# FFN down projection: part of the low-half weight splitting moved from the vector engine to a negated copy plus an accumulating DMA, with the down loops unrolled

A Trainium2 kernel in raw Bass, reviewed for correctness before it was run.

## The reference

~~~python
import math
import jax, jax.numpy as jnp
from jax import lax
import numpy as np
D_MODEL = 2048
BATCH = 1
SEQ = 256
DEPTH = 1
CHUNK = 64
EPS = 1e-6
MIX_WIDTH = D_MODEL
RET_HEAD_DIM = 128
RET_WIDTH = MIX_WIDTH // 2
RET_HEADS = RET_WIDTH // RET_HEAD_DIM
ROPE_BASE = 10000.0
SWA_HEAD_DIM = 64
SWA_WIDTH = MIX_WIDTH - RET_WIDTH
SWA_HEADS = SWA_WIDTH // SWA_HEAD_DIM
SWA_GQA_RATIO = 8
SWA_KV_HEADS = SWA_HEADS // SWA_GQA_RATIO
SWA_WINDOW = 128
WINDOW_CHUNKS = SWA_WINDOW // CHUNK
RET_COLS = 4 * RET_WIDTH
SWA_Q_COLS = SWA_HEADS * SWA_HEAD_DIM
SWA_KV_COLS = SWA_KV_HEADS * SWA_HEAD_DIM
SWA_COLS = SWA_Q_COLS + 2 * SWA_KV_COLS
IN_COLS = RET_COLS + SWA_COLS
D_FF = ((8 * D_MODEL // 3 + 255) // 256) * 256
CONV_WIDTH = 3
NEG_INF = -1e30
kernel_name = "hybrid_retention_swa_sink_convglu"
def rms_norm(x, g):
    xf = x.astype(jnp.float32)
    y = xf * lax.rsqrt(jnp.mean(xf * xf, axis=-1, keepdims=True) + EPS)
    return (y * g.astype(jnp.float32)).astype(x.dtype)
def rotary(x, pos):
    d = x.shape[-1]
    half = d // 2
    inv_freq = ROPE_BASE ** (-jnp.arange(half, dtype=jnp.float32) / half)
    ang = pos[:, None] * inv_freq[None, :]
    cos = jnp.cos(ang)[None, :, None, :]
    sin = jnp.sin(ang)[None, :, None, :]
    xf = x.astype(jnp.float32)
    x1, x2 = xf[..., :half], xf[..., half:]
    return jnp.concatenate([x1 * cos - x2 * sin, x1 * sin + x2 * cos], axis=-1).astype(x.dtype)
def retention(q, k, v, g, gn_gain):
    B, T, H, d = q.shape
    NC = T // CHUNK
    log_gamma = jnp.log1p(-jnp.exp2(-5.0 - jnp.arange(H, dtype=jnp.float32)))
    idx = jnp.arange(CHUNK, dtype=jnp.float32)
    decay_intra = jnp.exp(log_gamma[:, None, None] * jnp.abs(idx[:, None] - idx[None, :]))
    decay_q = jnp.exp((idx[:, None] + 1.0) * log_gamma[None, :])
    decay_k = jnp.exp((CHUNK - 1.0 - idx)[:, None] * log_gamma[None, :])
    decay_chunk = jnp.exp(CHUNK * log_gamma)
    qc = q.reshape(B, NC, CHUNK, H, d)
    kc = k.reshape(B, NC, CHUNK, H, d)
    vc = v.reshape(B, NC, CHUNK, H, d)
    s = jnp.einsum('bnqhd,bnkhd->bnhqk', qc, kc) * decay_intra[None, None]
    o_intra = jnp.einsum('bnhqk,bnkhe->bnqhe', s, vc)
    def step(S, inp):
        qi, ki, vi = inp
        o = jnp.einsum('bqhd,bhde->bqhe', qi, S) * decay_q[None, :, :, None]
        S = S * decay_chunk[None, :, None, None] + jnp.einsum(
            'bkhd,bkhe->bhde', ki * decay_k[None, :, :, None], vi)
        return S, o
    S0 = jnp.zeros((B, H, d, d), jnp.float32)
    xs = (jnp.moveaxis(qc, 1, 0), jnp.moveaxis(kc, 1, 0), jnp.moveaxis(vc, 1, 0))
    _, o_inter = lax.scan(step, S0, xs)
    o = (o_intra + jnp.moveaxis(o_inter, 0, 1)).astype(jnp.float32).reshape(B, T, H, d)
    mu = jnp.mean(o, axis=-1, keepdims=True)
    var = jnp.mean(jnp.square(o - mu), axis=-1, keepdims=True)
    on = ((o - mu) * lax.rsqrt(var + EPS)).reshape(B, T, H * d) * gn_gain.astype(jnp.float32)
    return (jax.nn.silu(g.astype(jnp.float32)) * on).astype(q.dtype)
def swa_sink_attention(q, k, v, sinks):
    B, T, Hq, d = q.shape
    Hkv = k.shape[2]
    G = Hq // Hkv
    NC = T // CHUNK
    W = WINDOW_CHUNKS
    qc = q.reshape(B, NC, CHUNK, Hkv, G, d)
    kc = k.reshape(B, NC, CHUNK, Hkv, d)
    vc = v.reshape(B, NC, CHUNK, Hkv, d)
    pad = ((0, 0), (W - 1, 0), (0, 0), (0, 0), (0, 0))
    kp = jnp.pad(kc, pad)
    vp = jnp.pad(vc, pad)
    kb = jnp.concatenate([kp[:, j:j + NC] for j in range(W)], axis=2)
    vb = jnp.concatenate([vp[:, j:j + NC] for j in range(W)], axis=2)
    key_chunk = jnp.arange(NC)[:, None] - (W - 1) + (jnp.arange(W * CHUNK) // CHUNK)[None, :]
    valid = key_chunk >= 0
    s = jnp.einsum('bnqhgd,bnkhd->bhgnqk', qc, kb).astype(jnp.float32) * (d ** -0.5)
    s = jnp.where(valid[None, None, None, :, None, :], s, NEG_INF)
    sink = sinks.astype(jnp.float32).reshape(Hkv, G)[None, :, :, None, None, None]
    m = jnp.maximum(jnp.max(s, axis=-1, keepdims=True), sink)
    p = jnp.exp(s - m)
    denom = jnp.sum(p, axis=-1, keepdims=True) + jnp.exp(sink - m)
    pn = (p / denom).astype(v.dtype)
    o = jnp.einsum('bhgnqk,bnkhd->bnqhgd', pn, vb)
    return o.reshape(B, T, Hq * d)
def causal_depthwise_conv(a, w, b):
    F = a.shape[-1]
    y = lax.conv_general_dilated(
        a, w.reshape(CONV_WIDTH, 1, F).astype(a.dtype),
        window_strides=(1,), padding=[(CONV_WIDTH - 1, 0)],
        dimension_numbers=('NWC', 'WIO', 'NWC'), feature_group_count=F)
    return y + b
def setup_inputs(seed: int = 0) -> dict:
    key = jax.random.key(seed)
    ks = jax.random.split(key, 13)
    f32 = jnp.float32
    nrm = lambda k, shape: jax.random.normal(k, shape, f32)
    return {
        "x": nrm(ks[0], (BATCH, SEQ, D_MODEL)),
        "ln1": 1.0 + 0.02 * nrm(ks[1], (DEPTH, D_MODEL)),
        "w_in": nrm(ks[2], (DEPTH, D_MODEL, IN_COLS)) * D_MODEL ** -0.5,
        "b_swa": 0.02 * nrm(ks[3], (DEPTH, SWA_COLS)),
        "ret_gn": 1.0 + 0.02 * nrm(ks[4], (DEPTH, RET_WIDTH)),
        "sinks": nrm(ks[5], (DEPTH, SWA_HEADS)),
        "w_out": nrm(ks[6], (DEPTH, MIX_WIDTH, D_MODEL)) * MIX_WIDTH ** -0.5,
        "ln2": 1.0 + 0.02 * nrm(ks[7], (DEPTH, D_MODEL)),
        "w_ffn_in": nrm(ks[8], (DEPTH, D_MODEL, 2 * D_FF)) * D_MODEL ** -0.5,
        "conv_w": nrm(ks[9], (DEPTH, CONV_WIDTH, D_FF)) * CONV_WIDTH ** -0.5,
        "conv_b": 0.02 * nrm(ks[10], (DEPTH, D_FF)),
        "w_ffn_out": nrm(ks[11], (DEPTH, D_FF, D_MODEL)) * D_FF ** -0.5,
        "ln_f": 1.0 + 0.02 * nrm(ks[12], (D_MODEL,)),
    }
def reference(x, ln1, w_in, b_swa, ret_gn, sinks, w_out, ln2, w_ffn_in, conv_w, conv_b, w_ffn_out, ln_f):
    B, T, _ = x.shape
    pos = jnp.arange(T, dtype=jnp.float32)
    for l in range(DEPTH):
        h = rms_norm(x, ln1[l])
        p = h @ w_in[l]
        rq, rk, rv, rg = jnp.split(p[..., :RET_COLS], 4, axis=-1)
        sp = p[..., RET_COLS:] + b_swa[l]
        sq = sp[..., :SWA_Q_COLS]
        sk = sp[..., SWA_Q_COLS:SWA_Q_COLS + SWA_KV_COLS]
        sv = sp[..., SWA_Q_COLS + SWA_KV_COLS:]
        rq = rotary(rq.reshape(B, T, RET_HEADS, RET_HEAD_DIM), pos) * (RET_HEAD_DIM ** -0.5)
        rk = rotary(rk.reshape(B, T, RET_HEADS, RET_HEAD_DIM), pos)
        rv = rv.reshape(B, T, RET_HEADS, RET_HEAD_DIM)
        r_out = retention(rq, rk, rv, rg, ret_gn[l])
        s_out = swa_sink_attention(
            sq.reshape(B, T, SWA_HEADS, SWA_HEAD_DIM),
            sk.reshape(B, T, SWA_KV_HEADS, SWA_HEAD_DIM),
            sv.reshape(B, T, SWA_KV_HEADS, SWA_HEAD_DIM),
            sinks[l])
        mix = jnp.concatenate([r_out, s_out.astype(r_out.dtype)], axis=-1)
        x = x + mix @ w_out[l]
        h = rms_norm(x, ln2[l])
        u = h @ w_ffn_in[l]
        a, b = jnp.split(u, 2, axis=-1)
        a = causal_depthwise_conv(a, conv_w[l], conv_b[l])
        x = x + (jax.nn.gelu(a, approximate=False) * b) @ w_ffn_out[l]
    return rms_norm(x, ln_f)
_drawn_inputs = setup_inputs
def setup_inputs(seed=0):
    import zlib
    import numpy as np
    out = dict(_drawn_inputs(seed))
    spreads = {}
    factors = {'ln1': 2.961,
     'b_swa': 12.85,
     'ret_gn': 6.66,
     'sinks': 64.0,
     'ln2': 10.507,
     'conv_b': 14.99,
     'ln_f': 8.467}
    for name, (base, spread) in spreads.items():
        noise = np.random.default_rng([zlib.crc32(name.encode()), seed]).standard_normal(out[name].shape)
        drawn = base * np.exp(spread * noise) if base else spread * noise
        out[name] = __import__('jax').numpy.asarray(drawn.astype(out[name].dtype))
    for name, factor in factors.items():
        out[name] = (out[name] * factor).astype(out[name].dtype)
    return out
~~~

## The kernel before

This version passed the check below.

Parts that the change does not touch are left out, as marked.

~~~python
from contextlib import ExitStack
import numpy as np
import concourse.bass as bass
from concourse import mybir
F32 = mybir.dt.float32
F32R = mybir.dt.float32r
BF16 = mybir.dt.bfloat16
I32 = mybir.dt.int32
ALU = mybir.AluOpType
ACT = mybir.ActivationFunctionType
AX_X = mybir.AxisListType.X
P = 128
D_MODEL = 2048
SEQ = 256
TOK = SEQ // P
KT = D_MODEL // P
COLS = 512
EPS = 1e-6
CHUNK = 64
RET_HEADS = 8
RET_DIM = 128
RET_WIDTH = RET_HEADS * RET_DIM
SWA_HEADS = 16
SWA_DIM = 64
SWA_KV = 2
PAIRS = SWA_HEADS // 2
SWA_Q0 = 4 * RET_WIDTH
SWA_KV0 = SWA_Q0 + SWA_HEADS * SWA_DIM
KV_COLS = 2 * SWA_KV * SWA_DIM
KEYS1 = 192
D_FF = 5632
GROUPS = D_FF // COLS
FT = COLS // P
BLOCKS = D_MODEL // COLS
NEG = -1e30
ROOT_MAGIC = float(0x5F3759DF)
ROOT_STEPS = 9
WARM_UP = 8
RAW = 8
SPLIT = 4
KV_TILE = 0
Q_TILE = KV_TILE + 4
HEAD_TILE = Q_TILE + 16
OUT_TILE = HEAD_TILE + 8 * RET_HEADS
FFN_TILE = OUT_TILE + 8 * BLOCKS
GROUP_TILES = 16
DOWN_TILE = FFN_TILE + GROUP_TILES * GROUPS
FFT = D_FF // P
TILES = DOWN_TILE + 2 * FFT
G_RING = 8
C_LN1 = 0
C_LN2 = C_LN1 + KT
C_GN = C_LN2 + KT
C_QB = C_GN + RET_HEADS
C_CB = C_QB + PAIRS
C_W01 = C_CB + D_FF // P
C_W2 = C_W01 + 2 * (D_FF // P)
N_COLS = C_W2 + D_FF // P
COL_SETS = [(C_LN1, C_LN2), (C_LN2, C_W01), (C_W01, C_W2), (C_W2, N_COLS)]
OUT_ROWS = [(0, 1), (2, 3), (4, 5), (8, 9), (10, 12), (13, 14), (6, 11), (7, 15)]
OUT_NEEDS = [6, 6, 6, 6, 6, 6, 7, 8]
Y_PARTS0 = [slice(0, 1024), slice(1024, 2048)]
Y_PARTS1 = [slice(0, 640), slice(640, 1344), slice(1344, 2048)]
LAST_BANKS = [(2, 0), (3, 0), (2, 1), (3, 1)]
OUT_ORDER = ([(0, t) for t in range(7)] + [(1, t) for t in range(7)] + [(0, 7), (1, 7)]
             + [(b, t) for b in (2, 3) for t in range(8)])
TURN_AFTER = {17: 0, 19: 1, 26: 2}
def is_head_tile(n):
    return HEAD_TILE <= n < OUT_TILE
def landed_value(n):
    return 16 * sum(2 if is_head_tile(m) else 1 for m in range(n % RAW, n + 1, RAW))
def build(nc, x, ln1, w_in, b_swa, ret_gn, sinks, w_out, ln2, w_ffn_in, conv_w, conv_b, w_ffn_out,
          ln_f, ident_in, rope_in, mask_in, decay_in, y):
    x_v = x.rearrange("b (t p) d -> (b p) t d", p=P)
    y_v = y.rearrange("b (t p) d -> (b p) t d", p=P)
    w_in_v = w_in.rearrange("l (t p) n -> (l p) t n", p=P)
    w_head_v = w_in[:, :, 0:SWA_Q0].rearrange("l (t p) (g n) -> (l p) t g n", p=P, g=4)
    w_out_v = w_out.rearrange("l (t p) n -> (l p) t n", p=P)
    w_ffn_in_v = w_ffn_in.rearrange("l (t p) n -> (l p) t n", p=P)
    w_ffn_out_v = w_ffn_out.rearrange("l (t p) n -> (l p) t n", p=P)
    b_swa_row = b_swa.rearrange("l n -> (l n)")
    with ExitStack() as ctx:
        def sb(name, shape, dt=F32, scope=ctx):
            return scope.enter_context(nc.sbuf_tensor(name, shape, dt))
        def sem(name):
            return ctx.enter_context(nc.semaphore(name))
# ... lines 87 to 150 left out
        sums = sb("sums", [P, FT, SEQ])
        conv = sb("conv", [P, FT, SEQ])
        rstd_row = sb("rstd_row", [P, SEQ])
        rstd_wide = proj[:, 1].rearrange("p t g n -> p (t g n)")[:, 0:TOK * P].rearrange("p (t n) -> p t n", t=TOK)
        squares = proj[:, 0].rearrange("p t g n -> p (t g n)")[:, 0:COLS].rearrange("p (a n) -> p a n", a=2)
        last_squares = sums[:, 0:2, :]
        acc0, acc1, bank_s, bank_tr = (ctx.enter_context(nc.psum_tensor(name, [P, 2, COLS], F32))
                                       for name in ("acc0", "acc1", "bank_s", "bank_tr"))
        acc = [[pair[:, t, :] for t in range(TOK)] for pair in (acc0, acc1)]
        bank_s0, bank_s1, bank_t, bank_r = bank_s[:, 0, :], bank_s[:, 1, :], bank_tr[:, 0, :], bank_tr[:, 1, :]
        turn_banks = [bank_s0, bank_s1, bank_t, bank_r]
        a_banks, b_banks = (acc0, bank_s), (acc1, bank_tr)
        raw_landed = [sem(f"raw_landed{r}") for r in range(RAW)]
        hi_ready = sem("hi_ready")
        lo_ready = sem("lo_ready")
        tile_used = sem("tile_used")
        x_landed = [sem(f"x_landed{c}") for c in range(BLOCKS)]
        ln1_landed = sem("ln1_landed")
        ident_landed = sem("ident_landed")
        rows_landed = sem("rows_landed")
        bias_landed = sem("bias_landed")
        sink_landed = sem("sink_landed")
        rope_landed = sem("rope_landed")
        mask_landed = sem("mask_landed")
        decay_landed = sem("decay_landed")
# ... lines 176 to 250 left out
        last_done = sem("last_done")
        scaled = sem("scaled")
        y_by_act = sem("y_by_act")
        y_by_pool = sem("y_by_pool")
        y_by_dve = sem("y_by_dve")
        y_stored = sem("y_stored")
        block = ctx.enter_context(nc.Block())
        @block.sync
        def _(sp):
            def free_raw(n):
                if not isinstance(n, int) or n >= RAW:
                    sp.wait_ge(lo_ready, n - RAW + 1)
            def load(n, slot, source):
                free_raw(n)
                sp.dma_start(raw[:, slot, :].rearrange("p (t n) -> p t n", n=source.shape[-1]),
                             source).then_inc(raw_landed[slot], 16)
            def load_head(n, slot, head, k):
                free_raw(n)
                for q in range(2):
                    sp.dma_start(raw[:, slot, q * COLS:(q + 1) * COLS].rearrange("p (g n) -> p g n", g=4),
                                 w_head_v[:, 2 * k + q, :, bass.ds(head * RET_DIM, RET_DIM)]
                                 ).then_inc(raw_landed[slot], 16)
            def load_kv(n):
                load(n, n % RAW, w_in_v[:, 4 * n:4 * n + 4, SWA_KV0:SWA_KV0 + KV_COLS])
            def load_q(n):
                b, k = divmod(n - Q_TILE, 8)
                load(n, n % RAW, w_in_v[:, 2 * k:2 * k + 2, SWA_Q0 + b * COLS:SWA_Q0 + (b + 1) * COLS])
            def load_out(n):
                b, t = OUT_ORDER[n - OUT_TILE]
                r0, r1 = OUT_ROWS[t]
                load(n, n % RAW, w_out_v[:, r0:r1 + 1:r1 - r0, b * COLS:(b + 1) * COLS])
            def load_up(n, slot, k, first_col):
                load(n, slot, w_ffn_in_v[:, 2 * k:2 * k + 2, bass.ds(first_col, COLS)])
            def load_down(n, slot, kt, sweep):
                load(n, slot, w_ffn_out_v[:, bass.ds(kt, 1), 2 * sweep * COLS:2 * (sweep + 1) * COLS])
            def load_down_static(m):
                load_down(DOWN_TILE + m, (DOWN_TILE + m) % RAW, m % FFT, m // FFT)
            for c in range(BLOCKS):
                own = slice(c * COLS, (c + 1) * COLS)
                sp.dma_start(x_res[:, :, own], x_v[:, :, own]).then_inc(x_landed[c], 16)
                if c == 0:
                    sp.dma_start(ident[:], ident_in).then_inc(ident_landed, 16)
                load_kv(KV_TILE + c)
            for n in range(Q_TILE, RAW):
# ... lines 295 to 297 left out
            v0 = SWA_KV * SWA_DIM
            sp.wait_ge(kv_ready, TOK)
            sp.dma_start(v_shift[0:64, 0, :], kv_tok[64:128, 0, v0:]).then_inc(shift_landed, 16)
            sp.dma_start(v_shift[64:128, 0, :], kv_tok[0:64, 1, v0:]).then_inc(shift_landed, 16)
            sp.dma_start(v_shift[0:64, 1, :], kv_tok[64:128, 1, v0:]).then_inc(shift_landed, 16)
            with sp.Fori(0, RET_HEADS // 2) as i:
                for j in range(2):
# ... lines 305 to 309 left out
            for k in range(8):
                load_up(FFN_TILE + k, (FFN_TILE + k) % RAW, k, 0)
            for k in range(8):
                load_up(FFN_TILE + 8 + k, (FFN_TILE + 8 + k) % RAW, k, D_FF)
            with sp.Fori(0, GROUPS - 1) as f:
                n = FFN_TILE + GROUP_TILES
                for k in range(8):
                    load_up(f * GROUP_TILES + (n + k), (n + k) % RAW, k, f * COLS + COLS)
                for k in range(8):
                    load_up(f * GROUP_TILES + (n + 8 + k), (n + 8 + k) % RAW, k, f * COLS + (COLS + D_FF))
            for m in range(16):
                load_down_static(m)
            sp.wait_ge(tile_used, DOWN_TILE)
            sp.dma_start(lnf_row[:], ln_f.partition_broadcast(P)).then_inc(lnf_landed, 16)
            with sp.Fori(0, 3) as i:
                for j in range(8):
                    n = DOWN_TILE + 16 + j
                    load_down(i * 8 + n, n % RAW, i * 8 + (16 + j), 0)
            for m in range(40, 48):
                load_down_static(m)
            with sp.Fori(0, 4) as i:
                for j in range(8):
                    n = DOWN_TILE + 48 + j
                    load_down(i * 8 + n, n % RAW, i * 8 + (4 + j), 1)
            for m in range(80, 88):
                load_down_static(m)
            for t, part, ready, count in ((0, Y_PARTS0[0], y_by_act, 1), (0, Y_PARTS0[1], y_by_pool, 1),
                                          (1, Y_PARTS1[0], y_by_dve, 1), (1, Y_PARTS1[1], y_by_act, 2),
                                          (1, Y_PARTS1[2], y_by_dve, 2)):
                sp.wait_ge(ready, count)
                sp.dma_start(y_v[:, t, part], y_tok[:, t, part]).then_inc(y_stored, 16)
            sp.wait_ge(y_stored, 5 * 16)
        @block.tensor
        def _(pe):
            mm, turn = nc.tensor.matmul, nc.tensor.transpose
            def three_pass(out, lhs_hi, lhs_lo, rhs_hi, rhs_lo, first, last):
                mm(out, lhs_hi, rhs_hi, start=first, stop=False, skip_group_check=True)
                mm(out, lhs_hi, rhs_lo, start=False, stop=False, skip_group_check=True)
                return mm(out, lhs_lo, rhs_hi, start=False, stop=last, skip_group_check=True)
            def half_tile(t, slot, banks, act_hi, act_lo, row_blocks, first, last):
                width = 2 * COLS // len(row_blocks)
# ... lines 351 to 356 left out
            def tile(n, slot, banks, act_hi, act_lo, row_blocks, first, last):
                pe.wait_ge(lo_ready, n + 1)
                half_tile(0, slot, banks, act_hi, act_lo, row_blocks, first, last)
                half_tile(1, slot, banks, act_hi, act_lo, row_blocks, first, last).then_inc(tile_used, 1)
# ... lines 361 to 511 left out
            def up_tile(n, slot, banks, k):
                pe.wait_ge(lo_ready, n + 1)
                for q in range(2):
                    for ft in range(FT):
# ... lines 516 to 525 left out
            def up_group(group, n, first_slot):
                pe.wait_ge(a_sum_ready, group * 2)
                for k in range(8):
                    up_tile(n + k, (first_slot + k) % SPLIT, a_banks, k)
                pe.wait_ge(b_sum_ready, group * 2)
                for k in range(8):
                    up_tile(n + 8 + k, (first_slot + k) % SPLIT, b_banks, k)
            def down_part(t, c, slot, ring, banks, first, last):
                own = slice(t * P, (t + 1) * P)
                return three_pass(banks[c][:, t, :], g_hi[:, ring, own], g_lo[:, ring, own],
                                  w_hi[:, slot, c * COLS:(c + 1) * COLS], w_lo[:, slot, c * COLS:(c + 1) * COLS],
                                  first, last)
            def down_tile(n, pairs, m, banks, first=False, last=False):
                pe.wait_ge(lo_ready, n + 1)
                if m % 2 == 0:
                    pe.wait_ge(g_lo_ready, pairs)
                for t in range(TOK):
                    for c in range(2):
                        ins = down_part(t, c, (DOWN_TILE + m) % SPLIT, m % G_RING, banks, first, last)
                ins.then_inc(tile_used, 1)
            for k in range(8):
                pe.wait_ge(h_lo_ready, KT // 2 + max(k + 1, 6))
                up_tile(FFN_TILE + k, (FFN_TILE + k) % SPLIT, a_banks, k)
                if k == 2:
                    x_turn_block(3)
                if k == 6:
                    pe.wait_ge(rstd_wide_ready, 1)
                    pe.wait_ge(h_lo_ready, KT)
                    for t in range(TOK):
                        ins = turn(bank_t[:, t * P:(t + 1) * P], rstd_wide[:, t, :], ident[:])
                    ins.then_inc(rstd_turned, 1)
            pe.wait_ge(rstd_row_ready, 1)
            for k in range(8):
                up_tile(FFN_TILE + 8 + k, (FFN_TILE + 8 + k) % SPLIT, b_banks, k)
            with pe.Fori(0, GROUPS - 1) as f:
                n = FFN_TILE + GROUP_TILES
                up_group(f + 1, f * GROUP_TILES + n, n % SPLIT)
            pe.wait_ge(a_sum_ready, GROUPS * 2)
            for m in range(8):
                down_tile(DOWN_TILE + m, m // 2 + 1, m, a_banks, m == 0)
            with pe.Fori(0, 4) as i:
                for j in range(8):
                    down_tile(i * 8 + (DOWN_TILE + 8 + j), i * 4 + (4 + j // 2 + 1), 8 + j, a_banks)
            for m in range(40, 44):
                down_tile(DOWN_TILE + m, m // 2 + 1, m, a_banks, False, m == 43)
            pe.wait_ge(b_sum_ready, GROUPS * 2)
            for m in range(44, 48):
                down_tile(DOWN_TILE + m, m // 2 + 1, m, b_banks, m == 44)
            with pe.Fori(0, 4) as i:
                for j in range(8):
                    down_tile(i * 8 + (DOWN_TILE + 48 + j), i * 4 + (24 + j // 2 + 1), 48 + j, b_banks)
            for m in range(80, 84):
                down_tile(DOWN_TILE + m, m // 2 + 1, m, b_banks)
            for c, m in ((0, 84), (0, 85), (0, 86), (1, 84), (1, 85), (1, 86), (0, 87), (1, 87)):
                if c == 0:
                    pe.wait_ge(lo_ready, DOWN_TILE + m + 1)
                    pe.wait_ge(g_lo_ready, m // 2 + 1)
                ins = down_part(0, c, (DOWN_TILE + m) % SPLIT, m % G_RING, b_banks, False, m == 87)
                if m == 87:
                    ins.then_inc(last_done, 1)
            for c in range(2):
                for m in range(84, 88):
                    ins = down_part(1, c, (DOWN_TILE + m) % SPLIT, m % G_RING, b_banks, False, m == 87)
                ins.then_inc(last_done, 1)
        @block.scalar
        def _(act):
            run = nc.scalar.activation
            def hi(n, turn=0, tiles=0, landings=0):
                if n >= TILES:
                    return
                act.wait_ge(raw_landed[n % RAW], turn * landings + landed_value(n))
                if n >= SPLIT:
                    act.wait_ge(tile_used, turn * tiles + (n - SPLIT + 1))
                run(w_hi[:, n % SPLIT, :], raw[:, n % RAW, :], ACT.Copy).then_inc(hi_ready, 1)
            def turned_hi(g, column, count):
                act.wait_ge(h_turned, count)
                for q in range(2):
                    kt = 2 * g + q
                    ins = run(h_hi[:, kt, :], turn_banks[g % 4][:, q * SEQ:(q + 1) * SEQ], ACT.Copy,
                              scale=cols[:, column + kt:column + kt + 1])
                ins.then_inc(h_hi_ready, 1)
            def to_sbuf(parity, last_tile, ready):
                act.wait_ge(tile_used, last_tile + 1)
                for t in range(TOK):
                    run(proj[:, parity, t, :, :], acc[parity][t][:].rearrange("p (g n) -> p g n", g=4),
                        ACT.Copy, scale=rstd[:, t:t + 1]).then_inc(ready, 1)
            act.dma_start(rows[0:KT, 0, :], ln1.rearrange("l (r n) -> (l r) n", n=P)).then_inc(ln1_landed, 16)
            hi(0)
# ... lines 614 to 618 left out
            for t in range(TOK):
                hi(SPLIT + t)
                if t:
                    act.wait_ge(sumsq_ready, t)
                run(x_squares, x_res[:, t, :], ACT.Square, accum_out=sumsq[:, t, 0:1]).then_inc(sumsq_ready, 1)
            for n in range(SPLIT + TOK, Q_TILE + 12):
                hi(n)
# ... lines 626 to 634 left out
            def tanh_gate(s, j):
                act.wait_ge(head_in_sbuf, s * TOK + TOK)
                run(gate_t[:], proj[:, j, :, 3, :], ACT.Tanh, scale=0.5).then_inc(gate_t_ready, 1)
            def exp_scores(s):
                act.wait_ge(sink_in_ready, s + 1)
                for c in range(4):
# ... lines 641 to 643 left out
                    run(probs[:, own], probs[:, own], ACT.Exp, bias=neg_max[:, c:c + 1],
                        accum_out=p_sum[:, c:c + 1]).then_inc(probs_ready, 1)
                run(sink_e[:], sink_in[:], ACT.Exp).then_inc(probs_ready, 1)
            def qk_out(s):
                act.wait_ge(qk_turned, s + 1)
                run(qk_t[:], bank_t[:].rearrange("p (w n) -> p w n", w=2), ACT.Copy).then_inc(qk_t_ready, 1)
            def probs_out(s):
                act.wait_ge(probs_turned, s + 1)
                run(p_t[:], bank_s0[:].rearrange("p (a b n) -> p a b n", a=2, b=2), ACT.Copy).then_inc(p_t_ready, 1)
            def mix_out(s, pair):
                act.wait_ge(mix_turned, s + 1)
                run(mix_hi[:, bass.ds(s, 1), :], bank_r[:, 0:SEQ].rearrange("p (o n) -> p o n", o=1), ACT.Copy,
                    scale=cols[:, bass.ds(s + C_GN, 1)]).then_inc(mix_hi_ready, 1)
                run(mix_hi[:, bass.ds(pair + RET_HEADS, 1), :],
                    bank_r[:, SEQ:2 * SEQ].rearrange("p (o n) -> p o n", o=1), ACT.Copy).then_inc(mix_hi_ready, 1)
            def attention_step(s, j, pair, split, last):
                split(0)
# ... lines 661 to 700 left out
            def half_copy(banks, group, half, ready):
                own = slice(2 * half, 2 * half + 2)
                if half == 0 and banks is a_banks:
                    act.wait_ge(g_ready, group * 2)
                run(sums[:, own, :], banks[half][:, :, SEQ:2 * SEQ], ACT.Copy).then_inc(ready, 1)
            def tap2(group, half):
                act.wait_ge(a_norm_ready, group * 2 + (half + 1))
# ... lines 708 to 717 left out
            def g_round(pair, kt, m):
                if not (isinstance(pair, int) and pair < G_RING // 2):
                    act.wait_ge(tile_used, pair * 2 + (DOWN_TILE - G_RING + 2))
                run(g_hi[:, m % G_RING:m % G_RING + 2, :], g_tok[:, bass.ds(kt, 2), :], ACT.Copy
                    ).then_inc(g_hi_ready, 1)
# ... lines 723 to 746 left out
            for k in range(8, GROUP_TILES):
# ... lines 748 to 750 left out
                if k in (12, 13):
                    gelu(0, k - 12)
            with act.Fori(0, GROUPS - 2) as f:
                up_group(f + 1, FFN_TILE + GROUP_TILES, f)
            up_group(GROUPS - 1, FFN_TILE + GROUP_TILES * (GROUPS - 1), 0)
            for m in (0, 2):
                g_round(m // 2, m, m)
            b_copies(GROUPS - 1, DOWN_TILE)
            def down_step(m, turn=0, first_kt=0):
                if m % 2 == 0:
                    g_round(turn * 4 + (m // 2 + 2), turn * 8 + first_kt, m + 4)
                hi(DOWN_TILE + m + SPLIT, turn, 8, 16)
            for m in range(8):
                down_step(m, 0, m + 4)
            with act.Fori(0, 4) as i:
                for j in range(8):
                    down_step(8 + j, i, 12 + j)
            for m in range(40, 48):
                down_step(m, 0, (m + 4) % FFT)
                if m == 46:
                    for t in range(2 * TOK):
                        last_square_sum(t // TOK, t % TOK, t)
            with act.Fori(0, 4) as i:
                for j in range(8):
                    down_step(48 + j, i, 8 + j)
            for m in range(80, 84):
                down_step(m, 0, m + 4 - FFT)
            for i, (c, t) in enumerate(LAST_BANKS):
                last_square_sum(c, t, 2 * TOK + i)
                if (c, t) == (BLOCKS - 1, 0):
                    act.wait_ge(rstd_ready, 3)
                    act.wait_ge(scaled, TOK * 2 + 2)
                    run(y_tok[:, 0, Y_PARTS0[0]], y_tok[:, 0, Y_PARTS0[0]], ACT.Copy,
                        scale=rstd[:, 0:1]).then_inc(y_by_act, 1)
            act.wait_ge(rstd_ready, 4)
            act.wait_ge(scaled, TOK * BLOCKS)
            run(y_tok[:, 1, Y_PARTS1[1]], y_tok[:, 1, Y_PARTS1[1]], ACT.Copy, scale=rstd[:, 1:2]).then_inc(y_by_act, 1)
        @block.vector
        def _(dve):
            tt, ts, stt = nc.vector.tensor_tensor, nc.vector.tensor_scalar, nc.vector.scalar_tensor_tensor
            def lo(n, turn=0, tiles=0):
                if n >= TILES:
                    return
                dve.wait_ge(hi_ready, turn * tiles + (n + 1))
                tt(w_lo[:, n % SPLIT, :], raw[:, n % RAW, :], w_hi[:, n % SPLIT, :].bitcast(F32),
                   ALU.subtract).then_inc(lo_ready, 1)
            def turned_lo(g, column, count):
                dve.wait_ge(h_hi_ready, count)
                for q in range(2):
                    kt = 2 * g + q
                    ins = stt(out=h_lo[:, kt, :], in0=turn_banks[g % 4][:, q * SEQ:(q + 1) * SEQ],
                              scalar=cols[:, column + kt:column + kt + 1], in1=h_hi[:, kt, :].bitcast(F32),
                              op0=ALU.mult, op1=ALU.subtract)
                ins.then_inc(h_lo_ready, 1)
            def inverse_root(call, value, out, last_done, own=slice(0, TOK)):
                steps = 0
                guess, less_half, product = root_y[:, own], root_h[:, own], root_t[:, own]
# ... lines 808 to 812 left out
                ts(less_half, value, -0.5, None, ALU.mult)
                then_wait(ts(guess.bitcast(I32), value.bitcast(I32), -0.5, ROOT_MAGIC, ALU.mult, ALU.add))
                for newton in range(3):
                    then_wait(tt(product, guess, guess, ALU.mult))
                    then_wait(tt(product, product, less_half, ALU.mult))
                    if newton < 2:
                        then_wait(stt(out=guess, in0=product, scalar=1.5, in1=guess, op0=ALU.add, op1=ALU.mult))
                assert steps == ROOT_STEPS
                stt(out=out, in0=product, scalar=1.5, in1=guess, op0=ALU.add, op1=ALU.mult).then_inc(last_done, 1)
            def inverse_rms(squares_counted, which, own=slice(0, TOK)):
                dve.wait_ge(sumsq_ready, squares_counted)
                if which == 1:
                    sums = sumsq[:, :, 0]
                else:
                    nc.vector.reduce_sum(sq_sum[:, own], sumsq[:, own, :], AX_X).then_inc(sq_sum_ready, 1)
                    dve.wait_ge(sq_sum_ready, which - 1)
                    sums = sq_sum[:, own]
                ts(meansq[:, own], sums, 1.0 / D_MODEL, EPS, ALU.mult, ALU.add).then_inc(meansq_ready, 1)
                dve.wait_ge(meansq_ready, which)
                inverse_root(0 if which == 1 else RET_HEADS + which - 1, meansq[:, own], rstd[:, own], rstd_ready, own)
# ... lines 833 to 854 left out
            for t in range(TOK):
                stt(out=kv_tok[:, t, :], in0=acc[1][t][:, 0:KV_COLS], scalar=rstd[:, t:t + 1], in1=kv_bias[:],
                    op0=ALU.mult, op1=ALU.add).then_inc(kv_ready, 1)
            dve.wait_ge(kv_ready, TOK)
            for d in range(2):
# ... lines 860 to 870 left out
            def q_out(b):
                for pair in range(4 * b, 4 * b + 4):
                    dve.wait_ge(q_turned, 4 * b + 4)
                    c = pair % 2 * SEQ
                    ts(q_t[:, pair, :], turn_banks[pair % 4 // 2][:, c:c + SEQ],
                       cols[:, C_QB + pair:C_QB + pair + 1], SWA_DIM ** -0.5, ALU.add, ALU.mult).then_inc(q_ready, 1)
            for n in range(11, 18):
                lo(n)
# ... lines 879 to 891 left out
            def mask_scores(s):
                dve.wait_ge(scores_done, s + 1)
                parts = ((bank_s0, 0, 0, P), (bank_s1, 2 * P, P, KEYS1))
                for b, at, m, width in parts:
                    tt(probs[:, at:at + 2 * width].rearrange("p (a n) -> p a n", a=2),
                       b[:, 0:2 * width].rearrange("p (a n) -> p a n", a=2),
                       mask[:, m:m + width].unsqueeze(1).broadcast_to([P, 2, width]), ALU.add).then_inc(masked, 1)
            def score_max(s, pair):
                dve.wait_ge(masked, s * 2 + 2)
# ... lines 901 to 912 left out
            def rotate(s, j):
# ... lines 914 to 917 left out
                dve.wait_ge(rot_b_ready, s * 4 + 4)
                tt(qk_rot[:], rot_a[:], rot_b[:], ALU.add).then_inc(rot_ready, 1)
            def swish(s, j):
                dve.wait_ge(gate_t_ready, s + 1)
                stt(out=gate[:], in0=gate_t[:], scalar=1.0, in1=proj[:, j, :, 3, :],
                    op0=ALU.add, op1=ALU.mult).then_inc(gate_ready, 1)
            def denominators(s):
                dve.wait_ge(probs_ready, s * 5 + 5)
                tt(denom[:], p_sum[:], sink_e[:], ALU.add).then_inc(denom_ready, 1)
                dve.wait_ge(denom_ready, s + 1)
                nc.vector.reciprocal(r_denom[:], denom[:]).then_inc(r_denom_ready, 1)
# ... lines 929 to 938 left out
            def group_norm(s):
# ... lines 940 to 946 left out
                dve.wait_ge(o_mv_ready, s * 2 + 2)
                ts(o_var[:], o_mv[:, :, 1], EPS, None, ALU.add).then_inc(o_var_ready, 1)
                dve.wait_ge(o_var_ready, s + 1)
                inverse_root(s + 1, o_var[:], o_rstd[:], o_rstd_ready)
# ... lines 951 to 992 left out
            def add_block(b, last_tile, banks, added):
                dve.wait_ge(tile_used, last_tile + 1)
                for t in range(TOK):
                    own = x_res[:, t, b * COLS:(b + 1) * COLS]
                    tt(own, own, banks[t][:], ALU.add).then_inc(added, 1)
            def turned_block(b):
                for g in (2 * b, 2 * b + 1):
# ... lines 1000 to 1007 left out
            def sum_a(group, half):
                own = slice(2 * half, 2 * half + 2)
                dve.wait_ge(a_copied, group * 2 + (half + 1))
                tt(sums[:, own, :], a_banks[half][:, :, 0:SEQ], sums[:, own, :], ALU.add).then_inc(a_sum_ready, 1)
                dve.wait_ge(a_sum_ready, group * 2 + (half + 1))
                tt(sums[:, own, :], sums[:, own, :], rstd_row[:].unsqueeze(1).broadcast_to([P, 2, SEQ]),
# ... lines 1014 to 1027 left out
            def gate_b(group, half):
                own = slice(2 * half, 2 * half + 2)
                dve.wait_ge(b_copied, group * 2 + (half + 1))
                tt(sums[:, own, :], b_banks[half][:, :, 0:SEQ], sums[:, own, :], ALU.add).then_inc(b_sum_ready, 1)
                dve.wait_ge(b_sum_ready, group * 2 + (half + 1))
                dve.wait_ge(gate_ready2, group * 2 + (half + 1))
# ... lines 1034 to 1073 left out
            for half in range(2):
                gate_b(GROUPS - 1, half)
            def down_step(m, turn=0, first_kt=0):
                if m % 2 == 0:
                    g_rest(turn * 4 + (m // 2 + 2), turn * 8 + first_kt, m + 4)
                lo(DOWN_TILE + m + SPLIT, turn, 8)
            def add_out(i, c, t, banks):
                own = x_res[:, t, c * COLS:(c + 1) * COLS]
                tt(own, own, banks[c % 2][:, t, :], ALU.add).then_inc(ffn_added, 1)
                times_gain(c, t, i + 1)
            def times_gain(c, t, count):
                own = slice(c * COLS, (c + 1) * COLS)
                dve.wait_ge(ffn_added, count)
                tt(y_tok[:, t, own], x_res[:, t, own], lnf_row[:, own], ALU.mult).then_inc(scaled, 1)
            for m in range(8):
                down_step(m, 0, m + 4)
            with dve.Fori(0, 4) as i:
                for j in range(8):
                    down_step(8 + j, i, 12 + j)
            for m in range(40, 48):
                if m == 44:
                    dve.wait_ge(lnf_landed, 16)
                    dve.wait_ge(tile_used, DOWN_TILE + FFT)
                if m >= 44:
                    add_out(m - 44, (m - 44) // TOK, m % TOK, a_banks)
                down_step(m, 0, (m + 4) % FFT)
            with dve.Fori(0, 4) as i:
                for j in range(8):
                    down_step(48 + j, i, 8 + j)
            for m in range(80, 84):
                down_step(m, 0, m + 4 - FFT)
            for i, (c, t) in enumerate(LAST_BANKS):
                dve.wait_ge(last_done, i + 1)
                add_out(2 * TOK + i, c, t, b_banks)
                if c == BLOCKS - 1:
                    inverse_rms(TOK + TOK * BLOCKS + TOK * 2 + i + 1, 3 + t, slice(t, t + 1))
            dve.wait_ge(rstd_ready, 4)
            dve.wait_ge(scaled, TOK * BLOCKS)
            for part in (Y_PARTS1[0], Y_PARTS1[2]):
                ts(y_tok[:, 1, part], y_tok[:, 1, part], rstd[:, 1:2], None, ALU.mult).then_inc(y_by_dve, 1)
        @block.gpsimd
        def _(pool):
            def query_copy(j, pair):
                nc.gpsimd.tensor_copy(q_now[:, j, :].unsqueeze(1), q_t[:, bass.ds(pair, 1), :]).then_inc(q_now_ready, 1)
            def attention_step(s, j, next_pair):
                pool.wait_ge(head_in_sbuf, s * TOK + TOK)
                for t in range(TOK):
                    for half in range(2):
# ... lines 1122 to 1125 left out
                if next_pair is not None:
                    pool.wait_ge(scores_done, s + 1)
                    query_copy(1 - j, next_pair)
                pool.wait_ge(gate_ready, s + 1)
                pool.wait_ge(o_norm_ready, s * 2 + 2)
                nc.gpsimd.tensor_tensor(mix_tok[:, :, 0, :], gate[:], o_norm[:], ALU.mult).then_inc(ret_ready, 1)
            for source, at, count in ((ln2, C_LN2, KT), (ret_gn, C_GN, RET_HEADS), (conv_b, C_CB, D_FF // P)):
# ... lines 1133 to 1136 left out
            conv_rows = conv_w.rearrange("l w (r n) -> (l w r) n", n=P)
            pool.dma_start(rows[0:C_W2 - C_W01, 2, :], conv_rows[0:C_W2 - C_W01, :]).then_inc(rows_landed, 16)
            pool.dma_start(rows[0:N_COLS - C_W2, 3, :], conv_rows[C_W2 - C_W01:, :]).then_inc(rows_landed, 16)
            pool.dma_start(kv_bias[:], b_swa_row[PAIRS * P:].partition_broadcast(P)).then_inc(bias_landed, 16)
            pool.dma_start(neg_sink[:], sinks.rearrange("l n -> (l n)").partition_broadcast(P)
                           ).then_inc(sink_landed, 16)
            pool.dma_start(rope[:], rope_in).then_inc(rope_landed, 16)
            pool.dma_start(mask[:], mask_in).then_inc(mask_landed, 16)
            pool.dma_start(decay[:], decay_in).then_inc(decay_landed, 16)
            nc.gpsimd.memset(k_diag[:], 0.0).then_inc(zeroed, 1)
            pool.wait_ge(q_ready, PAIRS)
            query_copy(0, 0)
            pool.wait_ge(rope_landed, 16)
            with pool.Fori(0, RET_HEADS // 2 - 1) as i:
                attention_step(i * 2, 0, i + 4)
                attention_step(i * 2 + 1, 1, i + 1)
            attention_step(RET_HEADS - 2, 0, PAIRS - 1)
            attention_step(RET_HEADS - 1, 1, None)
            def scale_gate(group):
                for half in range(2):
                    own = slice(2 * half, 2 * half + 2)
                    pool.wait_ge(gelu_ready, group * 2 + (half + 1))
                    nc.gpsimd.tensor_tensor(conv[:, own, :], conv[:, own, :],
                                            rstd_row[:].unsqueeze(1).broadcast_to([P, 2, SEQ]),
                                            ALU.mult).then_inc(gate_ready2, 1)
            scale_gate(0)
            with pool.Fori(0, GROUPS - 1) as f:
                scale_gate(f + 1)
            pool.wait_ge(rstd_ready, 3)
            pool.wait_ge(scaled, TOK * 2 + 2)
            nc.gpsimd.tensor_scalar(y_tok[:, 0, Y_PARTS0[1]], y_tok[:, 0, Y_PARTS0[1]], rstd[:, 0:1], None,
                                    ALU.mult).then_inc(y_by_pool, 1)
def tables():
    half = RET_DIM // 2
    freq = 10000.0 ** (-np.arange(half, dtype=np.float64) / half)
    angle = (np.arange(SEQ)[:, None] * freq[None, :]).reshape(TOK, P, half).transpose(1, 0, 2)
    cos, sin = np.cos(angle), np.sin(angle)
    rope = np.stack([np.concatenate([cos, cos], -1), np.concatenate([-sin, sin], -1)], 2)
    query, key = np.arange(SEQ)[:, None] // CHUNK, np.arange(SEQ)[None, :] // CHUNK
    seen = (key <= query) & (key >= query - 1)
    mask = np.where(seen, 0.0, NEG)
# ... lines 1178 to 1184 left out
_INS = ["x", "ln1", "w_in", "b_swa", "ret_gn", "sinks", "w_out", "ln2", "w_ffn_in", "conv_w", "conv_b",
        "w_ffn_out", "ln_f"]
def kernel(**inputs):
# ... lines 1188 to 1193 left out
    args = [nc.dram_tensor(name, a.shape, mybir.dt.from_np(a.dtype), kind="ExternalInput").ap()
            for name, a in arrays.items()]
    out = nc.dram_tensor("out_y", (1, SEQ, D_MODEL), F32, kind="ExternalOutput").ap()
# ... lines 1197 to 1200 left out
~~~

## The change

The down projection splits every fp32 weight tile into a rounded high part and a low remainder, and the vector engine computes each remainder. For every fourth tile in the steady stretches of both sweeps, the scalar engine now also writes the negated rounded weights into `w_lo`. A GpSimd DMA then adds the raw weights onto them, which leaves the same remainder and relieves the vector engine. The hardware loops of the down phase become Python loops so that `by_dma(m)` can be decided per tile, and `neg_ready` and `acc_landed` order the new steps.

~~~diff
--- before.py
+++ after.py
@@ -64,8 +64,12 @@
 LAST_BANKS = [(2, 0), (3, 0), (2, 1), (3, 1)]
 OUT_ORDER = ([(0, t) for t in range(7)] + [(1, t) for t in range(7)] + [(0, 7), (1, 7)]
              + [(b, t) for b in (2, 3) for t in range(8)])
 TURN_AFTER = {17: 0, 19: 1, 26: 2}
+def by_dma(m):
+    return m % 4 == 3 and (8 <= m < 40 or 48 <= m < 80)
+def by_dma_count(m):
+    return sum(by_dma(k) for k in range(m + 1))
 def is_head_tile(n):
     return HEAD_TILE <= n < OUT_TILE
 def landed_value(n):
     return 16 * sum(2 if is_head_tile(m) else 1 for m in range(n % RAW, n + 1, RAW))
@@ -159,8 +163,10 @@
         acc = [[pair[:, t, :] for t in range(TOK)] for pair in (acc0, acc1)]
         bank_s0, bank_s1, bank_t, bank_r = bank_s[:, 0, :], bank_s[:, 1, :], bank_tr[:, 0, :], bank_tr[:, 1, :]
         turn_banks = [bank_s0, bank_s1, bank_t, bank_r]
         a_banks, b_banks = (acc0, bank_s), (acc1, bank_tr)
+        neg_ready = sem("neg_ready")
+        acc_landed = sem("acc_landed")
         raw_landed = [sem(f"raw_landed{r}") for r in range(RAW)]
         hi_ready = sem("hi_ready")
         lo_ready = sem("lo_ready")
         tile_used = sem("tile_used")
@@ -259,8 +265,10 @@
         def _(sp):
             def free_raw(n):
                 if not isinstance(n, int) or n >= RAW:
                     sp.wait_ge(lo_ready, n - RAW + 1)
+                if isinstance(n, int) and by_dma(n - RAW - DOWN_TILE):
+                    sp.wait_ge(acc_landed, 16 * by_dma_count(n - RAW - DOWN_TILE))
             def load(n, slot, source):
                 free_raw(n)
                 sp.dma_start(raw[:, slot, :].rearrange("p (t n) -> p t n", n=source.shape[-1]),
                              source).then_inc(raw_landed[slot], 16)
@@ -320,19 +328,9 @@
             for m in range(16):
                 load_down_static(m)
             sp.wait_ge(tile_used, DOWN_TILE)
             sp.dma_start(lnf_row[:], ln_f.partition_broadcast(P)).then_inc(lnf_landed, 16)
-            with sp.Fori(0, 3) as i:
-                for j in range(8):
-                    n = DOWN_TILE + 16 + j
-                    load_down(i * 8 + n, n % RAW, i * 8 + (16 + j), 0)
-            for m in range(40, 48):
-                load_down_static(m)
-            with sp.Fori(0, 4) as i:
-                for j in range(8):
-                    n = DOWN_TILE + 48 + j
-                    load_down(i * 8 + n, n % RAW, i * 8 + (4 + j), 1)
-            for m in range(80, 88):
+            for m in range(16, 88):
                 load_down_static(m)
             for t, part, ready, count in ((0, Y_PARTS0[0], y_by_act, 1), (0, Y_PARTS0[1], y_by_pool, 1),
                                           (1, Y_PARTS1[0], y_by_dve, 1), (1, Y_PARTS1[1], y_by_act, 2),
                                           (1, Y_PARTS1[2], y_by_dve, 2)):
@@ -536,8 +534,10 @@
                                   w_hi[:, slot, c * COLS:(c + 1) * COLS], w_lo[:, slot, c * COLS:(c + 1) * COLS],
                                   first, last)
             def down_tile(n, pairs, m, banks, first=False, last=False):
                 pe.wait_ge(lo_ready, n + 1)
+                if by_dma(m):
+                    pe.wait_ge(acc_landed, 16 * by_dma_count(m))
                 if m % 2 == 0:
                     pe.wait_ge(g_lo_ready, pairs)
                 for t in range(TOK):
                     for c in range(2):
@@ -562,20 +562,14 @@
                 up_group(f + 1, f * GROUP_TILES + n, n % SPLIT)
             pe.wait_ge(a_sum_ready, GROUPS * 2)
             for m in range(8):
                 down_tile(DOWN_TILE + m, m // 2 + 1, m, a_banks, m == 0)
-            with pe.Fori(0, 4) as i:
-                for j in range(8):
-                    down_tile(i * 8 + (DOWN_TILE + 8 + j), i * 4 + (4 + j // 2 + 1), 8 + j, a_banks)
-            for m in range(40, 44):
+            for m in range(8, 44):
                 down_tile(DOWN_TILE + m, m // 2 + 1, m, a_banks, False, m == 43)
             pe.wait_ge(b_sum_ready, GROUPS * 2)
             for m in range(44, 48):
                 down_tile(DOWN_TILE + m, m // 2 + 1, m, b_banks, m == 44)
-            with pe.Fori(0, 4) as i:
-                for j in range(8):
-                    down_tile(i * 8 + (DOWN_TILE + 48 + j), i * 4 + (24 + j // 2 + 1), 48 + j, b_banks)
-            for m in range(80, 84):
+            for m in range(48, 84):
                 down_tile(DOWN_TILE + m, m // 2 + 1, m, b_banks)
             for c, m in ((0, 84), (0, 85), (0, 86), (1, 84), (1, 85), (1, 86), (0, 87), (1, 87)):
                 if c == 0:
                     pe.wait_ge(lo_ready, DOWN_TILE + m + 1)
@@ -596,8 +590,10 @@
                 act.wait_ge(raw_landed[n % RAW], turn * landings + landed_value(n))
                 if n >= SPLIT:
                     act.wait_ge(tile_used, turn * tiles + (n - SPLIT + 1))
                 run(w_hi[:, n % SPLIT, :], raw[:, n % RAW, :], ACT.Copy).then_inc(hi_ready, 1)
+                if isinstance(n, int) and by_dma(n - DOWN_TILE):
+                    run(w_lo[:, n % SPLIT, :], raw[:, n % RAW, :], ACT.Copy, scale=-1.0).then_inc(neg_ready, 1)
             def turned_hi(g, column, count):
                 act.wait_ge(h_turned, count)
                 for q in range(2):
                     kt = 2 * g + q
@@ -761,20 +757,14 @@
                     g_round(turn * 4 + (m // 2 + 2), turn * 8 + first_kt, m + 4)
                 hi(DOWN_TILE + m + SPLIT, turn, 8, 16)
             for m in range(8):
                 down_step(m, 0, m + 4)
-            with act.Fori(0, 4) as i:
-                for j in range(8):
-                    down_step(8 + j, i, 12 + j)
-            for m in range(40, 48):
+            for m in range(8, 48):
                 down_step(m, 0, (m + 4) % FFT)
                 if m == 46:
                     for t in range(2 * TOK):
                         last_square_sum(t // TOK, t % TOK, t)
-            with act.Fori(0, 4) as i:
-                for j in range(8):
-                    down_step(48 + j, i, 8 + j)
-            for m in range(80, 84):
+            for m in range(48, 84):
                 down_step(m, 0, m + 4 - FFT)
             for i, (c, t) in enumerate(LAST_BANKS):
                 last_square_sum(c, t, 2 * TOK + i)
                 if (c, t) == (BLOCKS - 1, 0):
@@ -791,8 +781,11 @@
             def lo(n, turn=0, tiles=0):
                 if n >= TILES:
                     return
                 dve.wait_ge(hi_ready, turn * tiles + (n + 1))
+                if by_dma(n - DOWN_TILE):
+                    dve.sem_inc(lo_ready, 1)
+                    return
                 tt(w_lo[:, n % SPLIT, :], raw[:, n % RAW, :], w_hi[:, n % SPLIT, :].bitcast(F32),
                    ALU.subtract).then_inc(lo_ready, 1)
             def turned_lo(g, column, count):
                 dve.wait_ge(h_hi_ready, count)
@@ -1086,22 +1079,16 @@
                 dve.wait_ge(ffn_added, count)
                 tt(y_tok[:, t, own], x_res[:, t, own], lnf_row[:, own], ALU.mult).then_inc(scaled, 1)
             for m in range(8):
                 down_step(m, 0, m + 4)
-            with dve.Fori(0, 4) as i:
-                for j in range(8):
-                    down_step(8 + j, i, 12 + j)
-            for m in range(40, 48):
+            for m in range(8, 48):
                 if m == 44:
                     dve.wait_ge(lnf_landed, 16)
                     dve.wait_ge(tile_used, DOWN_TILE + FFT)
                 if m >= 44:
                     add_out(m - 44, (m - 44) // TOK, m % TOK, a_banks)
                 down_step(m, 0, (m + 4) % FFT)
-            with dve.Fori(0, 4) as i:
-                for j in range(8):
-                    down_step(48 + j, i, 8 + j)
-            for m in range(80, 84):
+            for m in range(48, 84):
                 down_step(m, 0, m + 4 - FFT)
             for i, (c, t) in enumerate(LAST_BANKS):
                 dve.wait_ge(last_done, i + 1)
                 add_out(2 * TOK + i, c, t, b_banks)
@@ -1161,8 +1148,14 @@
                                             ALU.mult).then_inc(gate_ready2, 1)
             scale_gate(0)
             with pool.Fori(0, GROUPS - 1) as f:
                 scale_gate(f + 1)
+            for m in range(2 * FFT):
+                if by_dma(m):
+                    n = DOWN_TILE + m
+                    pool.wait_ge(neg_ready, by_dma_count(m))
+                    pool.dma_start(w_lo[:, n % SPLIT, :], raw[:, n % RAW, :].bitcast(F32R),
+                                   accum_op=ALU.add).then_inc(acc_landed, 16)
             pool.wait_ge(rstd_ready, 3)
             pool.wait_ge(scaled, TOK * 2 + 2)
             nc.gpsimd.tensor_scalar(y_tok[:, 0, Y_PARTS0[1]], y_tok[:, 0, Y_PARTS0[1]], rstd[:, 0:1], None,
                                     ALU.mult).then_inc(y_by_pool, 1)
~~~

## The check

The check is the build for the chip, then a run in the instruction-level simulator with its race detector on. The run must end, and the outputs must be finite and agree with the reference within bounds. The ways it can end:

A. it passes
B. a data race: two accesses to the same memory (SBUF, PSUM or DRAM) that nothing orders, a PSUM bank conflict among them
C. a semaphore race: a wait that different increments can meet, or an increment or clear that is not ordered with a wait and can change what the wait sees
D. deadlock or hang: instructions wait on each other for ever, whether the build finds the cycle, the simulator stops, or the run times out
E. NaN or inf turns up in an output or on the way
F. wrong values: finite, but they differ from the reference by more than the check allows
G. a read of memory that was never written or still holds another tile's data, or an access out of bounds
H. the build refuses the kernel: no space, an operand or instruction that the hardware rules do not allow, or a check of the builder such as low-precision accumulation
I. the chip stops the program with an error

## The review, before the run

**Constants.** `DOWN_TILE` is 292, so it is 0 mod 4 and 4 mod 8. The `by_dma` tiles are m = 11, 15, …, 39 and 51, 55, …, 79, sixteen in all. All of them use split slot 3.

**`w_lo`, slot 3.**
- The negated copy follows `act.wait_ge(tile_used, … n - SPLIT + 1)`, so the PE has finished with the slot.
- The DMA waits `neg_ready`, and the PE waits `acc_landed, 16 * by_dma_count(m)`.
- Tile 43 returns to the vector engine. Its `lo` waits on a `hi` that already waited for the PE to use tile 39. Safe.

**`raw`.** A reload of a `by_dma` slot waits `acc_landed` as well as `lo_ready`. `acc_landed` follows both scalar reads and the DMA read. Tile 19 waits for count 1 (tile 11), and tile 87 waits for count 16 (tile 79). Safe.

**`acc_landed` sharing.** DMA k+1 needs the negated copy of a later tile. That copy needs the PE to have used tile k, and the PE had waited for `16*k`. Two accumulates are never in flight together, so partial counts do not mix.

**Unrolling.**
- For m = 8..47, `(m + 4) % FFT` equals the old `i*8 + 12 + j`, then 0..7.
- For m = 48..83, `m + 4 - FFT` starts at 8, as before.
- `pairs = m // 2 + 1` matches both old loop expressions.
- `lo` lacks the `isinstance` guard, but its `n` stays an int because the trip is passed in `turn`. Values from earlier phases give m below 8.

**Deadlock.** For tile m the chain is PE(m-4), scalar copy, GpSimd DMA, PE(m). The load of m+8 follows. GpSimd reaches its DMA loop after the last `scale_gate`, which the scalar engine feeds before the down steps. There is no cycle.

**Numerics.** Symmetric rounding makes the negated copy equal to -hi. Adding raw gives the old remainder, provided the float32r-viewed source keeps its fp32 bits. The Trainium skill's DMA page says such a source is read as float32, and that accumulate and cast both belong to the GpSimd queue. Whether the builder accepts an accumulate into a float32r tile is a smaller risk.

**Least trusted: `dve.sem_inc(lo_ready, 1)`.** `lo_ready` is a running count, and every consumer reads value n+1 as "tiles 0..n are split". Until now every increment rode on a completing vector `tensor_tensor`, so increments arrived in tile order. The new increment is a bare semaphore operation. The Trainium skill's PSUM page classes these as sequencer-only: they wait for earlier engine instructions to be dispatched, not completed.

Work it out at m = 11 (n = 303):
- `down_step(6)` issues the subtract for tile 302, which should raise `lo_ready` to 303.
- `down_step(7)` has odd m, so there is no `g_rest`. It only does `wait_ge(hi_ready, 304)` and `sem_inc`.
- `hi_ready` 304 says the scalar engine rounded tile 303. That needs the PE past tile 299, and nothing in it implies that the subtract of tile 302 has finished.
- So 302 completed subtracts plus this bare increment also reach 303.
- The PE's wait for tile 302 (`lo_ready, n + 1` = 303) can then pass while `w_lo` slot 2 is still being written.
- The load of tile 310 waits for the same 303 and could overwrite `raw` under that subtract.

The pattern repeats at fifteen of the sixteen tiles. No wait on `lo_ready` for tile n-1 precedes the `sem_inc`, and no separate semaphore is used.

Ordinary timing probably hides it. A subtract takes a little over 1 µs, while consecutive `hi` copies are spaced by the PE's twelve 512-column matmuls. An actual overlap is therefore less likely than the detector objecting that two unordered increments can satisfy one wait. If the simulator retires the increment in order behind the vector pipeline, the version would pass.

Chances: A 26, B 9, C 45, D 2, E 1, F 4, G 1, H 11, I 1.

Forecast: C

## The result

The version failed with a semaphore race.

~~~text
SemaphoreRace: DVE (I-6432) increments semaphore 111:lo_ready from 303 to 304 and is not ordered after SP (I-584)'s wait for it >= 301, which can be met by DVE (I-6424) (incremented it to 301) and also by this update: on hardware the wait may pass after either.
~~~

## The repair

A later version passed the same check. Against the failing version:

~~~diff
--- before.py
+++ after.py
@@ -258,20 +258,22 @@
         scaled = sem("scaled")
         y_by_act = sem("y_by_act")
         y_by_pool = sem("y_by_pool")
         y_by_dve = sem("y_by_dve")
         y_stored = sem("y_stored")
         block = ctx.enter_context(nc.Block())
         @block.sync
         def _(sp):
             def free_raw(n):
-                if not isinstance(n, int) or n >= RAW:
+                if not isinstance(n, int):
                     sp.wait_ge(lo_ready, n - RAW + 1)
+                elif n >= RAW:
+                    sp.wait_ge(lo_ready, n - RAW + 1 - by_dma_count(n - RAW - DOWN_TILE))
                 if isinstance(n, int) and by_dma(n - RAW - DOWN_TILE):
                     sp.wait_ge(acc_landed, 16 * by_dma_count(n - RAW - DOWN_TILE))
             def load(n, slot, source):
                 free_raw(n)
                 sp.dma_start(raw[:, slot, :].rearrange("p (t n) -> p t n", n=source.shape[-1]),
                              source).then_inc(raw_landed[slot], 16)
             def load_head(n, slot, head, k):
                 free_raw(n)
                 for q in range(2):
@@ -528,19 +530,19 @@
                 pe.wait_ge(b_sum_ready, group * 2)
                 for k in range(8):
                     up_tile(n + 8 + k, (first_slot + k) % SPLIT, b_banks, k)
             def down_part(t, c, slot, ring, banks, first, last):
                 own = slice(t * P, (t + 1) * P)
                 return three_pass(banks[c][:, t, :], g_hi[:, ring, own], g_lo[:, ring, own],
                                   w_hi[:, slot, c * COLS:(c + 1) * COLS], w_lo[:, slot, c * COLS:(c + 1) * COLS],
                                   first, last)
             def down_tile(n, pairs, m, banks, first=False, last=False):
-                pe.wait_ge(lo_ready, n + 1)
+                pe.wait_ge(lo_ready, n + 1 - by_dma_count(m))
                 if by_dma(m):
                     pe.wait_ge(acc_landed, 16 * by_dma_count(m))
                 if m % 2 == 0:
                     pe.wait_ge(g_lo_ready, pairs)
                 for t in range(TOK):
                     for c in range(2):
                         ins = down_part(t, c, (DOWN_TILE + m) % SPLIT, m % G_RING, banks, first, last)
                 ins.then_inc(tile_used, 1)
             for k in range(8):
@@ -566,19 +568,19 @@
             for m in range(8, 44):
                 down_tile(DOWN_TILE + m, m // 2 + 1, m, a_banks, False, m == 43)
             pe.wait_ge(b_sum_ready, GROUPS * 2)
             for m in range(44, 48):
                 down_tile(DOWN_TILE + m, m // 2 + 1, m, b_banks, m == 44)
             for m in range(48, 84):
                 down_tile(DOWN_TILE + m, m // 2 + 1, m, b_banks)
             for c, m in ((0, 84), (0, 85), (0, 86), (1, 84), (1, 85), (1, 86), (0, 87), (1, 87)):
                 if c == 0:
-                    pe.wait_ge(lo_ready, DOWN_TILE + m + 1)
+                    pe.wait_ge(lo_ready, DOWN_TILE + m + 1 - by_dma_count(m))
                     pe.wait_ge(g_lo_ready, m // 2 + 1)
                 ins = down_part(0, c, (DOWN_TILE + m) % SPLIT, m % G_RING, b_banks, False, m == 87)
                 if m == 87:
                     ins.then_inc(last_done, 1)
             for c in range(2):
                 for m in range(84, 88):
                     ins = down_part(1, c, (DOWN_TILE + m) % SPLIT, m % G_RING, b_banks, False, m == 87)
                 ins.then_inc(last_done, 1)
         @block.scalar
@@ -777,19 +779,18 @@
             run(y_tok[:, 1, Y_PARTS1[1]], y_tok[:, 1, Y_PARTS1[1]], ACT.Copy, scale=rstd[:, 1:2]).then_inc(y_by_act, 1)
         @block.vector
         def _(dve):
             tt, ts, stt = nc.vector.tensor_tensor, nc.vector.tensor_scalar, nc.vector.scalar_tensor_tensor
             def lo(n, turn=0, tiles=0):
                 if n >= TILES:
                     return
                 dve.wait_ge(hi_ready, turn * tiles + (n + 1))
                 if by_dma(n - DOWN_TILE):
-                    dve.sem_inc(lo_ready, 1)
                     return
                 tt(w_lo[:, n % SPLIT, :], raw[:, n % RAW, :], w_hi[:, n % SPLIT, :].bitcast(F32),
                    ALU.subtract).then_inc(lo_ready, 1)
             def turned_lo(g, column, count):
                 dve.wait_ge(h_hi_ready, count)
                 for q in range(2):
                     kt = 2 * g + q
                     ins = stt(out=h_lo[:, kt, :], in0=turn_banks[g % 4][:, q * SEQ:(q + 1) * SEQ],
                               scalar=cols[:, column + kt:column + kt + 1], in1=h_hi[:, kt, :].bitcast(F32),
~~~

## Which parts matter

Each of these was run through the same check:

- only the part of the repair at lines 786 to 786 (from `dve.sem_inc(lo_ready, 1)`) of the failing version: deadlocked ("DeadlockException: Deadlock detected! / simulate(): machine quiescent with 10 timeline(s) still parked — deadlock: /   core 0 I-3163: parked on SemWait { wait: SyncWait { sync_type: semaphore, id: 111, ant_name: Some("lo_ready"), wait_mode: sem_ge_imm, wait_value: Some(313), wait_reg: None }, receive_overhead_ns: 12 }")
- the repair without its part at lines 267 to 269 (from `if not isinstance(n, int) or n >= RAW:`) of the failing version: deadlocked ("DeadlockException: Deadlock detected! / simulate(): machine quiescent with 16 timeline(s) still parked — deadlock: /   core 0 I-3438: parked on SemWait { wait: SyncWait { sync_type: semaphore, id: 111, ant_name: Some("lo_ready"), wait_mode: sem_ge_imm, wait_value: Some(325), wait_reg: None }, receive_overhead_ns: 12 }")
- the repair without its part at lines 537 to 537 (from `pe.wait_ge(lo_ready, n + 1)`) of the failing version: deadlocked ("DeadlockException: Deadlock detected! / simulate(): machine quiescent with 10 timeline(s) still parked — deadlock: /   core 0 I-3163: parked on SemWait { wait: SyncWait { sync_type: semaphore, id: 111, ant_name: Some("lo_ready"), wait_mode: sem_ge_imm, wait_value: Some(313), wait_reg: None }, receive_overhead_ns: 12 }")
- the repair without its part at lines 575 to 575 (from `pe.wait_ge(lo_ready, DOWN_TILE + m + 1)`) of the failing version: deadlocked ("DeadlockException: Deadlock detected! / simulate(): machine quiescent with 17 timeline(s) still parked — deadlock: /   core 0 I-4041: parked on SemWait { wait: SyncWait { sync_type: semaphore, id: 111, ant_name: Some("lo_ready"), wait_mode: sem_ge_imm, wait_value: Some(377), wait_reg: None }, receive_overhead_ns: 12 }")
- only the part of the repair at lines 267 to 269 (from `if not isinstance(n, int) or n >= RAW:`) of the failing version: failed with a semaphore race, as before
- only the part of the repair at lines 537 to 537 (from `pe.wait_ge(lo_ready, n + 1)`) of the failing version: failed with a semaphore race, as before

## Why

**The fault.** The change makes `lo` answer for some tiles with `dve.sem_inc(lo_ready, 1)`, where every other increment of `lo_ready` rides on a completing `tensor_tensor`. `lo_ready` is a running count: a wait for n + 1 is read as "tiles 0 to n are split". That holds only if increments arrive in tile order. The bare increment follows `dve.wait_ge(hi_ready, …)` and nothing makes it wait for the subtracts just before it to finish.

**The tool's numbers.** `DOWN_TILE` is 292, so the step from 303 to 304 belongs to tile 303, m = 11, the first `by_dma` tile. The vector engine reaches it in `down_step(7)`.
- SP's wait for 301 is `sp.wait_ge(lo_ready, n - RAW + 1)` with n = 308. It protects the raw slot of tile 300.
- Before the bare increment, `hi_ready` must reach 304. The scalar engine's `hi(303)` waits for `tile_used` 300, so the PE is only known to have finished tiles 0 to 299.
- The subtracts of tiles 300, 301 and 302 may all still be open. With the count at 300, the bare increment makes 301, and SP's wait passes without tile 300's subtract.

The intended source is the subtract of tile 300, which the tool calls I-6424. Hence "the wait may pass after either".

**The repair.** Line 786 is the cure: with the bare increment gone, `lo_ready` counts only completed subtracts. Running only the SP part or only the PE part at line 537 left the race as before.

The three wait edits fit consumers to the smaller count. Tile n now needs n + 1 minus the `by_dma` tiles up to it; for a `by_dma` tile, `acc_landed` covers the rest. The runs show each is needed:
- **Only line 786, or all but line 537.** The parked value is 313. PE's `down_tile` for m = 20 waits for 313 before using tile 312. Subtracts through tile 315 give 316 - 4 = 312. The next is tile 316's, whose `hi` waits for `tile_used` 313, which the PE raises at the end of tile 312.
- **All but the SP part.** SP waits for 325 before loading tile 332. Subtracts through tile 331 give 332 - 8 = 324. The 325th is tile 332's own, which needs that load. The PE's wait for tile 332 is also for 333 - 8 = 325, so the printed instruction may be that one.
- **All but line 575.** The PE waits for 292 + 84 + 1 = 377. Only 380 - 16 = 364 increments ever come.

Splitting the `isinstance` test in `free_raw` leaves the old wait for loop-valued n.

This removes the hazard itself; no increment of `lo_ready` can now overtake an unfinished subtract. The unrolling, the negated copy, the accumulating DMA and `acc_landed` stay unchanged in the passing version.

**Not settled.** The deadlock messages do not name the engine; the values above are counted from the code. Only one bare increment is reported, though the same code runs at all sixteen `by_dma` tiles. Keeping the increment behind a wait for `lo_ready` >= n on the vector engine was not run.

## On a chip

It can do harm: the Trainium skill's PSUM page says semaphore operations are sequencer-only and wait for earlier engine instructions to be dispatched, not completed. An early count could let the PE read `w_lo` while it is being written, or let a load overwrite `raw` under an unfinished subtract. No chip run is shown, so how often the timing would allow it is open.

## The review in hindsight

The review was right, in both letter and line. The deciding step was asking whether the bare `sem_inc` waits for earlier subtracts to complete, and finding that `hi_ready` 304 needs the PE past tile 299 and says nothing of the subtract of tile 302.

It did not carry that bound through. It worked only tile 302, the wait for 303 and the load of tile 310. "That needs the PE past tile 299" leaves the subtracts of 300 and 301 open as well, and the tool reported the wait for 301, which guards the load of tile 308. The early release can therefore reach three tiles back.

## What to carry to other kernels

When an engine drops an instruction that carried a counting increment, do not replace it with a bare semaphore operation that nothing makes wait for the earlier work to complete. By itself it is ordered after dispatch of earlier work, not after completion, and can stand in for an increment still owed. The passing version lets the count cover only completing instructions and orders the moved work by another semaphore, `acc_landed`; check that both halves are there. If the count shrinks, recompute every wait on it on every engine, tails included: here each wait edit left out ended in a deadlock.
